# A change to a kernel

A Trainium2 kernel in raw Bass. Each change is traced through the code before it is run; then its result is given, and at the end why.

## The inputs

From the reference program:

~~~python
D_MODEL = 1024
BATCH = 1
SEQ = 512
DEPTH = 1
D_MIX = D_MODEL
D_LRU = D_MIX // 2
D_CONV = D_MIX - D_LRU
LRU_HEADS = 8
LRU_HEAD_DIM = D_LRU // LRU_HEADS
LRU_CONV_WIDTH = 4
LRU_C = 8.0
LRU_A_MIN = 0.9
LRU_A_MAX = 0.999
CONV_GROUPS = 8
CONV_GROUP_DIM = D_CONV // CONV_GROUPS
CONF_KERNEL = 31
PEER_HEADS = 8
PEER_N_KEYS = 128
PEER_N_EXPERTS = PEER_N_KEYS ** 2
PEER_D_QUERY = 256
PEER_HALF = PEER_D_QUERY // 2
PEER_TOPK = 16
PEER_BLOCK = 128
EPS = 1e-6
DEPTH_2 = 2
N_A_LAYERS = DEPTH_2 // 2
N_B_LAYERS = DEPTH_2 - N_A_LAYERS
MEM_TOKENS = 256
D_FF = 2816
HEAD_DIM = 64
MEM_HEADS = 4
MEM_WIDTH = MEM_HEADS * HEAD_DIM
MLSTM_HEADS = 4
MLSTM_HEAD_DIM = 192
MLSTM_WIDTH = MLSTM_HEADS * MLSTM_HEAD_DIM
MLSTM_CHUNK = 128
CONV_WIDTH = 4
DILATED_GROUPS = ((128, 1), (512, 4), (2048, 16))
HEADS_PER_GROUP = 4
N_DIL_HEADS = HEADS_PER_GROUP * len(DILATED_GROUPS)
DIL_WIDTH = N_DIL_HEADS * HEAD_DIM
A_IN_WIDTH = 4 * MLSTM_WIDTH + 2 * MLSTM_HEADS + MEM_WIDTH
def setup_inputs(seed=0):
    out = dict(first_inputs(seed))
    for name, value in second_inputs(seed + 1).items():
        if name != "x":
            out[name + "_2"] = value
    return out
def setup_inputs(seed=0):
    import zlib
    import numpy as np
    out = dict(_drawn_inputs(seed))
    spreads = {}
    factors = {'lru_b_rg': 6.167,
     'lru_b_ig': 5.49,
     'beta_lru': 3.066,
     'beta_conv': 2.846,
     'ffn1_norm_2': 4.884,
     'ffn2_norm_2': 5.554,
     'mix_norm_2': 4.38,
     'mem_norm_2': 8.0,
     'mem_q_norm_2': 8.0,
     'mem_k_norm_2': 8.0,
     'a_h_norm_2': 5.69,
     'b_q_norm_2': 8.0,
     'kv_norm_2': 8.0,
     'kv_k_norm_2': 8.0,
     'rel_bias_2': 3.005}
    for name, (base, spread) in spreads.items():
        noise = np.random.default_rng([zlib.crc32(name.encode()), seed]).standard_normal(out[name].shape)
        drawn = base * np.exp(spread * noise) if base else spread * noise
        out[name] = __import__('jax').numpy.asarray(drawn.astype(out[name].dtype))
    for name, factor in factors.items():
        out[name] = (out[name] * factor).astype(out[name].dtype)
    return out
~~~

## The kernel

This version passes the check below. Parts that the changes do not touch are left out, as marked.

~~~python
import itertools
from contextlib import ExitStack
import concourse.bass as bass
import numpy as np
from concourse import mybir
FP = mybir.dt.float32
FR = mybir.dt.float32r
HF = mybir.dt.float16
U32 = mybir.dt.uint32
ALU = mybir.AluOpType
ACT = mybir.ActivationFunctionType
AX = mybir.AxisListType.X
P = 128
T = 512
D = 1024
DC = D // P
TT = T // P
# ... lines 18 to 22 left out
HEADS, KEYS, TOPK = 8, 128, 16
HP = 2 * HEADS
# ... lines 25 to 27 left out
FC = FF // P
MEM_T, MEM_HEADS, HD = 256, 4, 64
LAYERS = 2
# ... lines 31 to 35 left out
DIL_HEADS, DIL_PER_GROUP = 12, 4
DIL_W = DIL_HEADS * HD
DILATIONS = ((128, 1), (512, 4), (2048, 16))
BUCKETS, MAX_DISTANCE = 32, 2048
# ... lines 40 to 46 left out
SLOTS = 4
PANEL = DC * P
# ... lines 49 to 54 left out
    at = 0
# ... lines 56 to 65 left out
IDENT, ONES, BLOCK, COUNT = 0, P, 2 * P, 3 * P
CONST_COLUMNS = 4 * P
TOEP = T + P
# ... lines 69 to 77 left out
        self.sum = self.tensor("residual_squares", T)
        self.square = self.tensor("square", 2, T)
        self.const = self.tensor("constants", CONST_COLUMNS)
        self.vec = self.tensor("vectors", VEC_COLUMNS)
        self.banks = ctx.enter_context(nc.psum_tensor("banks", [P, 8, T], FP))
        self.bank = [self.banks[:, b, :] for b in range(8)]
# ... lines 84 to 96 left out
        self.eps = EPS
        self.hidden = self.sem("hidden_ready")
        self.vector_order = Order(self.sem("vector_order"))
# ... lines 100 to 102 left out
    def sem(self, name):
        if name not in self.sems:
            self.sems[name] = self.ctx.enter_context(self.nc.semaphore(name))
            self.reached[name] = 0
        return self.sems[name]
    def v(self, name, column=0):
        at = VEC[name] + column
        return self.vec[:, at:at + 1]
class Space:
    def __init__(self, m, ctx, name, floats):
        self.m, self.floats, self.at = m, floats, 0
        m.spaces += 1
        self.region = m.tensor(f"{name}_space{m.spaces}", floats, ctx=ctx)
    def cut(self, at, *dims):
        n = int(np.prod(dims))
        assert at + n <= self.floats, (at, dims)
        flat = self.region[:, at:at + n]
        if len(dims) == 1:
            return flat
        if len(dims) == 2:
            return flat.rearrange("p (a b) -> p a b", a=dims[0])
        return flat.rearrange("p (a b c) -> p a b c", a=dims[0], b=dims[1])
    def take(self, *dims):
        view = self.cut(self.at, *dims)
        self.at += int(np.prod(dims))
        return view
class Scratch:
    def __init__(self, space, at):
        self.space, self.at = space, at
    def cut(self, at, *dims):
        return self.space.cut(self.at + at, *dims)
class Count:
    def __init__(self, m, name, total):
        self.sem, self.base = m.sem(name), m.reached[name] if name in m.reached else 0
        m.reached[name] = self.base + total
class Order:
    def __init__(self, sem):
        self.sem, self.n = sem, 0
    def step(self, eng, ins):
        ins.then_inc(self.sem, 1)
        self.n += 1
        eng.wait_ge(self.sem, self.n)
# ... lines 145 to 152 left out
def load_panel(m, sp, p, s, source, width=PANEL):
# ... lines 154 to 167 left out
def split_low(m, pool, n, widths=(PANEL,)):
    first = m.panels
    body = len(widths) * SLOTS if len(widths) > 1 else SLOTS
    with pool.Fori(0, n // body) as i:
        for k in range(body):
            s, width = k % SLOTS, widths[k % len(widths)]
            split_low_panel(m, pool, i * body + (first + k), s, width)
def split_low_panel(m, pool, p, s, width=PANEL):
    for ready, done, at in ((m.half_high, m.half_low, slice(0, HALF)), (m.high, m.low, slice(HALF, width))):
        pool.wait_ge(ready, p + 1)
        m.nc.gpsimd.tensor_tensor(m.w_lo[:, s % PARTS, at], m.ring[:, s, at], m.w_hi[:, s % PARTS, at].bitcast(FP),
                                  ALU.subtract).then_inc(done, 1)
def part_products(m, pe, at, out, s, chunks, hi, lo, first, last, ready=None):
# ... lines 181 to 195 left out
        ins = m.nc.tensor.matmul(out, w_lo, hi(c), start=False, stop=(last and c == chunks - 1))
# ... lines 197 to 211 left out
    first, fill0 = m.panels, m.fills // SLOTS
# ... lines 213 to 221 left out
    sq = m.sum if c == 0 else m.square[:, c % 2, :]
# ... lines 223 to 245 left out
        def _(pe):
            pe.sem_inc(m.used, PARTS)
            pe.sem_inc(m.half_used, PARTS)
            pe.sem_inc(m.hidden, 2)
            for b in range(SLOTS):
                pe.sem_inc(m.bank_free[b], 1)
def rms(m, src, dst, gain, chunks, width, scratch=None, residual=False):
    nc = m.nc
    sums = 1 if residual else chunks
    squared = Count(m, "norm_squared", 0 if residual else chunks)
    summed = Count(m, "norm_summed", sums)
    rooted = Count(m, "norm_rooted", 1)
    scaled = Count(m, "norm_scaled", chunks)
# ... lines 259 to 261 left out
        space = scratch or Space(m, ctx, "norm", 10 * width)
        sq, out = space.cut(0, 4, width), space.cut(0, 8, width)
        root, inv = space.cut(8 * width, width), space.cut(9 * width, width)
# ... lines 265 to 281 left out
            def _(pe):
                if residual:
                    nc.tensor.matmul(total[:, 0:width], m.const[:, ONES:ONES + P], m.sum[:, :],
                                     start=True, stop=True).then_inc(summed.sem, 1)
                for c in range(0 if residual else chunks):
                    pe.wait_ge(squared.sem, squared.base + c + 1)
                    nc.tensor.matmul(total[:, 0:width], m.const[:, ONES:ONES + P], sq[:, c % 4, :],
                                     start=(c == 0), stop=(c == chunks - 1)).then_inc(summed.sem, 1)
            @block.gpsimd
            def _(pool):
                if not callable(dst):
                    input_low(m, pool, nc.gpsimd, range(0, chunks, 2), lambda c: out[:, c, :], dst, high)
# ... lines 294 to 322 left out
    def __init__(self, m):
        self.m = m
        self.summed = Count(m, "scale_summed", 1)
        self.rooted = Count(m, "scale_rooted", 1)
# ... lines 327 to 340 left out
    def __init__(self, m, gain, hi, lo):
        self.m, self.gain, self.hi, self.lo = m, gain, hi, lo
        self.fresh = Count(m, "residual_fresh", DC)
        self.high = Count(m, "next_high", DC)
# ... lines 345 to 350 left out
    def split_low(self, dve, c):
        dve.wait_ge(self.high.sem, self.high.base + c + 1)
        self.m.nc.vector.scalar_tensor_tensor(out=self.lo(c), in0=self.m.x[:, c, :], scalar=self.gain(c),
                                              in1=self.hi(c).bitcast(FP), op0=ALU.mult, op1=ALU.subtract)
# ... lines 355 to 362 left out
    first, turn0 = m.panels, m.panels // SLOTS
    with nc.Block() as block:
        @block.sync
        def _(sp):
            weight_panels(m, sp, dram, DC, ahead)
        @block.gpsimd
        def _(pool):
            split_low(m, pool, DC)
        @block.scalar
        def _(act):
            for c in range(DC):
                split_next(m, act, turn0 + c // SLOTS, c % SLOTS)
                if then and c:
                    then.split_high(act, c - 1)
            if then:
                then.split_high(act, DC - 1)
        @block.tensor
        def _(pe):
            panel_products(m, pe, DC)
# ... lines 382 to 399 left out
        space = Space(m, ctx, "hybrid", 29904)
# ... lines 401 to 417 left out
def hybrid_branches(m, io, space, ahead, then):
    nc = m.nc
    C4 = LRU_C4
    take = space.take
# ... lines 422 to 428 left out
    root = take(2 * C4, T)
# ... lines 430 to 435 left out
    sq = take(C4, T)
# ... lines 437 to 439 left out
    inv = decay
    part = root[:, C4:C4 + 2, :]
    V = m.v
# ... lines 443 to 446 left out
    first, out_first = m.panels, m.panels + 4 * C4
# ... lines 448 to 452 left out
    side = m.sem("mix_side_loaded")
# ... lines 454 to 456 left out
    scale = RowScale(m)
    scaled = m.sem("mix_in_scaled")
# ... lines 459 to 469 left out
    squared = m.sem("gln_squared")
    summed = m.sem("gln_summed")
    rooted = m.sem("gln_rooted")
    normed = m.sem("gln_scaled")
# ... lines 474 to 483 left out
        def _(sp):
            sp.dma_start(gate_w, io["lru_gates"]).then_inc(side, 16)
            weight_panels(m, sp, io["w_in"], IN, panels_ahead(io["w_out"]))
            m.panels += IN
            weight_panels(m, sp, io["w_out"], OUT, ahead)
            m.panels -= IN
            sp.wait_ge(side, 16)
        @block.gpsimd
        def _(pool):
            split_low(m, pool, IN)
            pool.wait_ge(loaded, 32)
            for k in range(PE_TAPS):
                if k >= DIAGS:
                    pool.wait_ge(diag_used, k - DIAGS + 1)
                nc.gpsimd.tensor_scalar(diag[:, k % DIAGS, :], m.const[:, IDENT:IDENT + P],
                                        V("conf_w", k), None, ALU.mult).then_inc(diag_ready, 1)
            m.panels += IN
            split_low(m, pool, OUT)
            m.panels -= IN
# ... lines 503 to 859 left out
GATHERED = 128
DENSE = T - GATHERED
COPIES = P // GATHERED
# ... lines 863 to 867 left out
PARKED = (ROUTE_PANELS + SPREAD_PANELS + LATE_PANELS) // EXPERT_GROUP
ROWS = 4
# ... lines 870 to 872 left out
def panels_ahead(dram, at=0, widths=(PANEL,) * SLOTS):
# ... lines 874 to 881 left out
def route(m, io, found):
    nc = m.nc
    first = m.panels
    u_first = first + HP
    U = ROUTE_PANELS
    side = m.sem("route_keys_loaded")
    q_ready = m.sem("route_q_ready")
    s_done = m.sem("route_scores_done")
    scale = RowScale(m)
# ... lines 891 to 895 left out
    stored = [m.sem(f"parked_stored{s}") for s in range(SLOTS)]
    NEVER = -3.0e38
    with ExitStack() as ctx:
        space = Space(m, ctx, "route", 26112 - SLOTS * GATHERED)
        take = space.take
        q = take(HP, T)
        keys = take(HP, KEYS)
# ... lines 903 to 906 left out
        hot = s2.rearrange("p (h a) (b k) -> p (h a b) k", a=1, k=TOPK)
# ... lines 908 to 919 left out
            def _(sp):
                sp.dma_start(keys, io["keys"]).then_inc(side, 16)
                weight_panels(m, sp, io["w_q"], HP, panels_ahead(io["experts"]))
                with sp.Fori(0, U // SLOTS) as i:
                    for k in range(SLOTS):
                        load_panel(m, sp, i * SLOTS + (u_first + SLOTS + k), k, panel(io["experts"], i * SLOTS + SLOTS + k))
                        sp.wait_ge(activated, i * SLOTS + k + 1)
                        sp.dma_start(panel(io["parked"], i * SLOTS + k, DENSE), buffers[:, k, :]).then_inc(stored[k], 16)
                sp.wait_ge(side, 16)
            @block.gpsimd
            def _(pool):
                for k in range(SLOTS):
                    pool.sem_inc(stored[k], 16)
                split_low(m, pool, HP + U)
# ... lines 934 to 1037 left out
def spread_gates(m, io, found, picked):
    nc = m.nc
    first, turn0, fill0 = m.panels, m.panels // SLOTS, m.fills // SLOTS
    U0 = ROUTE_PANELS
    U = SPREAD_PANELS
# ... lines 1043 to 1048 left out
    stored = [m.sem(f"parked_stored{s}") for s in range(SLOTS)]
    rows_ready = m.sem("spread_rows_ready")
    done = m.sem("spread_products")
# ... lines 1052 to 1060 left out
    with ExitStack() as ctx:
        space = Space(m, ctx, "spread", 2 * KEYS * SPREAD_T + SLOTS * DENSE + TT * HEADS + KEYS)
# ... lines 1063 to 1079 left out
        with nc.Block() as block:
            @block.vector
            def _(dve):
# ... lines 1083 to 1090 left out
                own = found[0:GATHERED, 0, :]
# ... lines 1092 to 1124 left out
            def _(pool):
                for h in range(2):
                    pool.sem_inc(gate_stored[h], 16)
                split_low(m, pool, U)
# ... lines 1129 to 1223 left out
class Picked:
    def __init__(self, m, ctx):
        self.expert = m.tensor("picked_experts", PICKS, dt=U32, ctx=ctx)
        self.gate = m.tensor("picked_gates", PICKS, ctx=ctx)
# ... lines 1228 to 1240 left out
        self.copied = m.sem("picked_copied")
# ... lines 1242 to 1252 left out
def use_rows(m, dve, picked, step):
    for k in range(PICKS):
        halves = picked.rows[:, k % ROWS, :].rearrange("p (w a n) -> p w a n", w=2, a=2)
# ... lines 1256 to 1274 left out
def parked_experts(m, io, picked):
    nc = m.nc
    E = EXPERT_GROUP
    U = LATE_PANELS
    U0 = ROUTE_PANELS + SPREAD_PANELS
    u_first, u_turn = m.panels, (m.panels - U0) // SLOTS
    first, turn0, fill0 = m.panels + U, (m.panels + U) // SLOTS, (m.fills + U) // SLOTS
    N = PARKED * E
    activated = m.sem("parked_activated")
    stored = [m.sem(f"parked_stored{s}") for s in range(SLOTS)]
# ... lines 1285 to 1289 left out
    with ExitStack() as ctx:
        space = Space(m, ctx, "parked", 2 * E * DENSE + (2 + SLOTS) * DENSE)
# ... lines 1292 to 1308 left out
        with nc.Block() as block:
            @block.sync
            def _(sp):
# ... lines 1312 to 1319 left out
                def load(g, c):
                    load_panel(m, sp, g * E + (first + SLOTS + c), c % SLOTS, panel(io["experts"], g * E + (N + SLOTS + c)))
# ... lines 1322 to 1342 left out
            def _(pool):
                pool.wait_ge(picked.turned, 1)
                for k in range(U + N):
                    split_low_panel(m, pool, u_first + k, k % SLOTS)
                    fetch_rows(m, pool, io, picked, k)
            @block.scalar
            def _(act):
                for k in range(U):
                    activate(m, act, buffers, (u_first + k) // SLOTS, k % SLOTS, u_turn, activated, stored)
                    weigh_rows(m, act, picked, k)
                for k in range(N):
                    split_next(m, act, turn0 + k // SLOTS, k % SLOTS)
                    weigh_rows(m, act, picked, U + k)
# ... lines 1356 to 1374 left out
            def _(dve):
# ... lines 1376 to 1380 left out
                own = lambda part: part[:, :, 0:GATHERED].bitcast(FP).unsqueeze(2).to_broadcast([P, DC, COPIES, GATHERED])
# ... lines 1382 to 1406 left out
def experts(m, io, picked, ahead):
# ... lines 1408 to 1410 left out
    first, turn0, fill0 = m.panels, m.panels // SLOTS, m.fills // SLOTS
# ... lines 1412 to 1418 left out
    with ExitStack() as ctx:
        space = Space(m, ctx, "experts", E * DENSE + (SLOTS + 2) * DENSE)
# ... lines 1421 to 1429 left out
        squared = m.sem("expert_squared")
# ... lines 1431 to 1457 left out
            def _(pool):
                for k in range(GROUPS * 2 * E):
                    split_low_panel(m, pool, first + k, k % SLOTS)
                    fetch_rows(m, pool, io, picked, step0 + k)
# ... lines 1462 to 1574 left out
class NormedScale:
    def __init__(self, m):
        self.m = m
        self.summed = Count(m, "normed_summed", 2)
        self.outer = Count(m, "normed_outer", 1)
        self.rooted = Count(m, "normed_rooted", 2)
    def sums(self, pe):
        m = self.m
        for bank, total in ((m.bank[6], m.sum[:, :]), (m.bank[7], m.square[:, 0, :])):
            m.nc.tensor.matmul(bank[:, :], m.const[:, ONES:ONES + P], total, start=True, stop=True)\
                .then_inc(self.summed.sem, 1)
    def root(self, act):
# ... lines 1587 to 1593 left out
        m, vec, order = self.m, self.m.nc.vector, self.m.vector_order
# ... lines 1595 to 1597 left out
        vec.scalar_tensor_tensor(out=total, in0=m.bank[7][:, :], scalar=1.0 / D, in1=total, op0=ALU.mult, op1=ALU.add)\
# ... lines 1599 to 1606 left out
def swiglu(m, gate_w, up_w, down_w, ahead, source, scale=RowScale, then=None, in_place=False):
    nc = m.nc
    run = m.panels
    first, turn0, fill0 = m.panels, m.panels // SLOTS, m.fills // SLOTS
    down, down_fill0 = first + 2 * FC, fill0 + 2 * FC // SLOTS
    DOWN = 3 * DC
    scaled = Count(m, "hidden_scaled", FC)
# ... lines 1614 to 1617 left out
    scale = scale and scale(m)
    stored = m.sem("result_stored")
    result = Count(m, "result_ready", 0 if then else DC)
    INSIDE = DC if in_place else 0
    with ExitStack() as ctx:
# ... lines 1623 to 1625 left out
        at = lambda t, f: t[:, bass.ds(f, 1), :].rearrange("p o t -> p (o t)")
        def place(f):
            return (m.n_hi[:, f, :], m.n_lo[:, f, :]) if f < INSIDE else (hi[:, f - INSIDE, :], lo[:, f - INSIDE, :])
        with nc.Block() as block:
# ... lines 1630 to 1646 left out
            def _(pool):
                split_low(m, pool, 2 * FC)
                m.panels += 2 * FC
                split_low(m, pool, DOWN, DOWN_WIDTHS)
                m.panels -= 2 * FC
# ... lines 1652 to 1685 left out
            def _(dve):
# ... lines 1687 to 1714 left out
                for c in range(DC):
# ... lines 1716 to 1724 left out
                    dve.sem_inc(m.bank_free[c % 4], 1)
# ... lines 1726 to 1729 left out
def head_rms(m, src, dst, gain, chunks, width, scratch):
    nc = m.nc
    sq = scratch.cut(0, 4, width)
    root = scratch.cut(4 * width, 4, width)
    squared = Count(m, "head_squared", chunks)
    summed = Count(m, "head_summed", chunks)
    rooted = Count(m, "head_rooted", chunks)
    scaled = Count(m, "head_scaled", chunks)
    with nc.Block() as block:
        @block.scalar
        def _(act):
            def roots(c):
                act.wait_ge(summed.sem, summed.base + c + 1)
                nc.scalar.activation(root[:, c % 4, :], m.bank[4 + c % 4][:, 0:width], ACT.Sqrt, bias=m.eps,
                                     scale=1.0 / HD).then_inc(rooted.sem, 1)
            for c in range(chunks):
                if c >= 4:
                    act.wait_ge(scaled.sem, scaled.base + c - 3)
                nc.scalar.activation(sq[:, c % 4, :], src(c), ACT.Square).then_inc(squared.sem, 1)
                if c >= 1:
                    roots(c - 1)
            roots(chunks - 1)
        @block.tensor
        def _(pe):
            for c in range(chunks):
                pe.wait_ge(squared.sem, squared.base + c + 1)
                if c >= 4:
                    pe.wait_ge(rooted.sem, rooted.base + c - 3)
                nc.tensor.matmul(m.bank[4 + c % 4][:, 0:width], m.const[:, BLOCK:BLOCK + P], sq[:, c % 4, :],
                                 start=True, stop=True).then_inc(summed.sem, 1)
        @block.vector
        def _(dve):
            for c in range(chunks):
                dve.wait_ge(rooted.sem, rooted.base + c + 1)
                m.vector_order.step(dve, nc.vector.reciprocal(root[:, c % 4, :], root[:, c % 4, :]))
                nc.vector.scalar_tensor_tensor(out=dst(c), in0=src(c), scalar=gain(c), in1=root[:, c % 4, :],
                                               op0=ALU.mult, op1=ALU.mult).then_inc(scaled.sem, 1)
def memory_keys_values(m, io, contexts):
    nc = m.nc
# ... lines 1769 to 1827 stand in the diff
        self.scale = scale or (lambda t: ATT_SCALE)
        self.q, self.k, self.value, self.span = q, k, value, span
        self.bias, self.group, self.chunk, self.off = bias, group, chunk, off
def memory_heads(q, memory, first_group, first_chunk, scale=None):
    keys, values = memory
    heads = []
    for h in range(MEM_HEADS):
        c, off = h // 2, HD * (h % 2)
        heads.append(Head(q=lambda t, c=c, off=off: q[off:off + HD, c, t * P:(t + 1) * P],
                          k=lambda a, b, c=c, off=off: keys[off:off + HD, c, a * P:b * P],
                          value=lambda s, h=h: values[:, s, h * HD:(h + 1) * HD],
                          span=lambda t: (0, MEM_T // P), bias=None, group=first_group + h,
                          chunk=first_chunk + c, off=off, scale=scale and scale(h)))
    return heads
def attention(m, heads, space, bunches):
    nc = m.nc
    H = len(heads)
    units = [(t, bunch) for t in range(TT) for bunch in bunches]
    U = len(units)
    at = [0] + list(itertools.accumulate(len(bunch) for _, bunch in units))
    N = at[U]
# ... lines 1849 to 1857 left out
    W = max(len(bunch) for bunch in bunches)
    top, negtop = space.take(4, W), space.take(4, W)
    den, inv = space.take(4, W), space.take(4, W)
    s_done = Count(m, "att_scores_done", N)
    s_read = Count(m, "att_scores_read", N)
    top_ready = Count(m, "att_top_ready", U)
    exp_done = Count(m, "att_exp_done", U)
    p_ready = Count(m, "att_weights_ready", N)
    turned = Count(m, "att_weights_turned", N)
# ... lines 1867 to 1870 left out
    def own(bunch):
# ... lines 1872 to 1885 left out
    with nc.Block() as block:
# ... lines 1887 to 1925 left out
        def _(dve):
            order = m.vector_order
            def read(g):
# ... lines 1929 to 2008 left out
SECOND_SEL, SECOND_MASK = 0, ML_HEADS * P
SECOND_HOT = SECOND_MASK + P
SECOND_COLUMNS = SECOND_HOT + TOEP
def turn_values(m, pe, act, values_t, values, chunks, turned, read):
    for j in range(chunks):
        bank = m.bank[4 + j % 4]
# ... lines 2015 to 2027 left out
    at = {0: 0, 1: P, 2: 5 * HD, 3: 7 * HD, 4: 9 * HD, 5: 12 * HD}
    return at[full], at[c] + p0
def turn_value(m, pe, act, values_t, values, c, turned, read):
    bank = m.bank[4 + c % 4]
# ... lines 2032 to 2040 left out
        at = value_columns(0 if c == 1 else 2)[1]
        m.nc.scalar.activation(values[:, :, at:at + HD], src[:, :, 0:HD], ACT.Copy)
        ins = m.nc.scalar.activation(values[:, :, at + P:at + P + HD], src[:, :, HD:P], ACT.Copy)
    else:
        at = value_columns(ML_FULL.index(c))[0]
        ins = m.nc.scalar.activation(values[:, :, at:at + P], src, ACT.Copy)
    ins.then_inc(read.sem, 1)
def mlstm_cell(m, io, memory, space, ahead):
    nc = m.nc
    take = space.take
    PAD = T + 4
    QK = 2 * ML_CHUNKS
    C = ML_CHUNKS
# ... lines 2054 to 2064 left out
    second = take(SECOND_HOT)
# ... lines 2066 to 2069 left out
    root = [space.cut(values_t_at + TT * T + T, T), space.cut(C * T + TT * T + T, T)]
    cell = space.cut(0, C, T)
    sq = m.square
    neg_m = [rows[:, h, :] for h in range(ML_HEADS)]
    guard = [rows[:, ML_HEADS + h, :] for h in range(ML_HEADS)]
    first, fill0 = m.panels, m.fills // SLOTS
    side = m.sem("ml_side_loaded")
# ... lines 2077 to 2093 left out
    scale = RowScale(m)
# ... lines 2095 to 2097 left out
        def _(sp):
            sp.dma_start(second, io["second"][:, 0:SECOND_HOT]).then_inc(side, 16)
            weight_panels(m, sp, io["a_w_in"], IN, ahead)
            sp.wait_ge(side, 16)
        @block.gpsimd
        def _(pool):
            split_low(m, pool, IN)
# ... lines 2105 to 2245 left out
                    ins = vec.scalar_tensor_tensor(out=qm[:, k, :], in0=qm[:, k, :], scalar=m.v("mem_q", 0),
                                                   in1=qm_root[:, k, :], op0=ALU.mult, op1=ALU.mult)
# ... lines 2248 to 2258 left out
    summed = m.sem("ml_cell_sums")
    squared = m.sem("ml_squared")
# ... lines 2261 to 2263 left out
    rooted = m.sem("ml_norm_rooted")
    scaled = m.sem("ml_scaled")
# ... lines 2266 to 2270 left out
    with nc.Block() as block:
# ... lines 2272 to 2310 left out
        def _(pool):
            def low(c):
                pool.wait_ge(high, c + 1)
                nc.gpsimd.tensor_tensor(m.n_lo[:, c, :], cell[:, c, :], m.n_hi[:, c, :].bitcast(FP), ALU.subtract)
            for h in range(H):
                if h >= 2:
                    pool.wait_ge(exps, (h - 1) * TT)
                nc.gpsimd.tensor_tensor(sets[h % 2][1], neg_m[h].rearrange("p (s t) -> p s t", s=TT),
                                        mask.unsqueeze(1).to_broadcast([P, TT, P]), ALU.add).then_inc(negated, 1)
            for c in range(4):
                low(c)
        @block.scalar
        def _(act):
            def exponents(h):
                w, diag = sets[h % 2]
                act.wait_ge(negated, h + 1)
                for sb in range(TT):
                    bias = ccol[:, sb, h:h + 1]
# ... lines 2329 to 2338 left out
            def norm_root(h):
                act.wait_ge(total, h + 1)
                if h >= 2:
                    act.wait_ge(scaled, h - 1)
                nc.scalar.activation(root[h % 2], m.bank[3][:, :], ACT.Sqrt, scale=1.0 / ML_HD).then_inc(rooted, 1)
            def highs(h):
                act.wait_ge(scaled, h + 1)
                for c in closes[h]:
                    nc.scalar.activation(m.n_hi[:, c, :], cell[:, c, :], ACT.Copy).then_inc(high, 1)
# ... lines 2348 to 2362 left out
        def _(dve):
# ... lines 2364 to 2372 left out
            def pieces(h):
                c, p0 = ML_HALF[h]
                return ((ML_FULL[h], slice(0, P)), (c, slice(p0, p0 + HD)))
            def close(h):
                p1 = HD - ML_HALF[h][1]
                rest = slice(p1, p1 + HD)
                dve.wait_ge(squared, 2 * h + 2)
                vec.scalar_tensor_tensor(out=sq[rest, 1, :], in0=sq[rest, 1, :], scalar=3 * EPS, in1=guard[h][rest, :],
# ... lines 2381 to 2386 left out
            def finish(h):
                dve.wait_ge(rooted, h + 1)
                order.step(dve, vec.reciprocal(root[h % 2], root[h % 2]))
                dve.wait_ge(gated, h + 1)
                for i, (c, at) in enumerate(pieces(h)):
                    ins = vec.tensor_tensor(cell[at, c, :], cell[at, c, :], root[h % 2][at, :], ALU.mult)
                ins.then_inc(scaled, 1)
            weigh(0)
            for h in range(H):
                if h:
                    close(h - 1)
                if h + 1 < H:
                    weigh(h + 1)
                if h:
                    finish(h - 1)
            close(H - 1)
            finish(H - 1)
            for c in (4, 5):
                dve.wait_ge(high, c + 1)
# ... lines 2406 to 2441 stand in the diff
    N = 2 * K6
    first, fill0 = m.panels, m.fills // SLOTS
    keys, values = kept.take(K6, T), kept.take(TT, DIL_W)
    scale = RowScale(m)
    evac = Count(m, "projection_evacuated", N)
    v_turned = Count(m, "values_turned", K6)
    v_read = Count(m, "values_turned_read", K6)
    squared, summed = Count(m, "head_squared", K6), Count(m, "head_summed", K6)
    rooted, scaled = Count(m, "head_rooted", K6), Count(m, "head_scaled", K6)
# ... lines 2451 to 2473 stand in the diff
                for j in range(N):
# ... lines 2475 to 2489 stand in the diff
                pe.wait_ge(rooted.sem, rooted.base + K6)
                turn_values(m, pe, None, values_t, values, K6, v_turned, v_read)
            @block.scalar
            def _(act):
# ... lines 2494 to 2501 stand in the diff
                        c = j - 1
                        act.wait_ge(evac.sem, evac.base + c + 1)
                        if c >= 4:
                            act.wait_ge(summed.sem, summed.base + c - 3)
                        nc.scalar.activation(sq[:, c % 4, :], keys[:, c, :], ACT.Square).then_inc(squared.sem, 1)
                    if j in ROOT_AT:
                        c = ROOT_AT.index(j)
                        act.wait_ge(summed.sem, summed.base + c + 1)
                        if c >= 4:
                            act.wait_ge(scaled.sem, scaled.base + c - 3)
                        nc.scalar.activation(root[:, c % 4, :], m.bank[4 + c % 4][:, :], ACT.Sqrt, bias=m.eps,
                                             scale=1.0 / HD).then_inc(rooted.sem, 1)
                turn_values(m, None, act, values_t, values, K6, v_turned, v_read)
            @block.vector
            def _(dve):
                order, vec = m.vector_order, nc.vector
                dve.sem_inc(then.fresh.sem, DC)
                scale.inverse(dve)
                for j in range(N):
                    out = keys[:, j, :] if j < K6 else values_t[:, j - K6, :]
                    dve.wait_ge(m.used, used_count(first + j))
                    order.step(dve, vec.tensor_tensor(out, m.bank[j % 4][:, :], m.sum[:, :], ALU.mult))
                    dve.sem_inc(m.bank_free[j % 4], 1)
                    dve.sem_inc(evac.sem, 1)
                    if j < DC:
                        then.split_low(dve, j)
                    if j in FINISH_AT:
                        c = FINISH_AT.index(j)
                        dve.wait_ge(rooted.sem, rooted.base + c + 1)
                        order.step(dve, vec.reciprocal(root[:, c % 4, :], root[:, c % 4, :]))
                        vec.scalar_tensor_tensor(out=keys[:, c, :], in0=keys[:, c, :], scalar=m.v("kv_k"),
                                                 in1=root[:, c % 4, :], op0=ALU.mult, op1=ALU.mult)\
                           .then_inc(scaled.sem, 1)
        m.panels += N
        m.fills += N
    return keys, values
def dilated_layer(m, io, shared, memory):
    with ExitStack() as ctx:
        space = Space(m, ctx, "dilated", 22688)
        dilated_attention(m, io, shared, memory, space, panels_ahead(io["b_w_out"]))
def dilated_attention(m, io, shared, memory, space, ahead):
    nc = m.nc
    K6 = DIL_W // P
    keys, values = shared
    q = space.take(DC, T)
    bias = [space.take(2 * P if h < DIL_PER_GROUP else T) for h in range(DIL_HEADS)]
    inv = space.take(TT, 2 * DC)
    sq = space.cut(space.at, DC, T)
    first, fill0 = m.panels, m.fills // SLOTS
    spread = m.sem("dil_bias_spread")
    evac = Count(m, "head_scaled", DC)
    squared, summed = Count(m, "head_squared", DC), Count(m, "head_summed", DC)
    rooted = Count(m, "head_rooted", 1)
    halves = m.const[:, BLOCK:BLOCK + P].rearrange("p (b a) -> p b a", b=2)[:, :, 0]
    scratch = io["bias_lines"]
    scale = RowScale(m)
    with nc.Block() as block:
        @block.sync
        def _(sp):
            for h in range(DIL_HEADS):
                n = 2 * P if h < DIL_PER_GROUP else T
                sp.dma_start(bias[h], bass.AP(scratch.tensor, h * P * TOEP + P - 1 + T - n, [[TOEP - 1, P], [1, n]]))\
                    .then_inc(spread, 16)
            weight_panels(m, sp, io["b_w_q"], DC, ahead)
            sp.wait_ge(spread, 16 * DIL_HEADS)
        @block.gpsimd
        def _(pool):
            split_low(m, pool, DC)
        @block.tensor
        def _(pe):
            def head_sums(c):
                pe.wait_ge(squared.sem, squared.base + c + 1)
                for t in range(TT):
                    ins = nc.tensor.matmul(m.bank[6][:, 2 * (t * DC + c):2 * (t * DC + c) + 2], sq[:, c, t * P:(t + 1) * P],
                                           halves, start=True, stop=True)
# ... lines 2577 to 2588 left out
        def _(act):
# ... lines 2590 to 2599 left out
            nc.scalar.activation(inv.rearrange("p t h -> p (t h)"), m.bank[6][:, 0:TT * 2 * DC], ACT.Sqrt,
                                 bias=m.eps, scale=1.0 / HD).then_inc(rooted.sem, 1)
# ... lines 2602 to 2618 left out
    for h in range(DIL_HEADS):
        c, off, g = h // 2, HD * (h % 2), h // DIL_PER_GROUP
        span = (lambda t: (max(t - 1, 0), t + 1)) if g == 0 else (lambda t: (0, t + 1))
        heads.append(Head(
# ... lines 2623 to 2625 left out
            bias=lambda t, h=h, span=span: bias[h][:, (span(t)[0] - t - 1) * P:],
# ... lines 2627 to 2670 left out
        feed_forward(m, io, 2, 1, (), source=source, in_place=True)
# ... lines 2672 to 2687 left out
        m.io = io
# ... lines 2689 to 2728 left out
    io = {"constants": constants(), "second": second_constants()}
    vec = np.zeros((P, VEC_COLUMNS), np.float32)
    def put(name, cols):
        vec[:cols.shape[0], VEC[name]:VEC[name] + cols.shape[1]] = cols
    for name, key in (("mix_g", "mix_norm_g"), ("ffn_g", "ffn_norm_g"), ("final_g", "final_norm_g"),
                      ("ffn1_g", "ffn1_norm_2"), ("ffn2_g", "ffn2_norm_2"), ("mix2_g", "mix_norm_2"),
                      ("mem_g", "mem_norm_2"), ("kv_g", "kv_norm_2"), ("lru_w", "lru_conv_w"),
                      ("lru_b", "lru_conv_b"), ("b_rg", "lru_b_rg"), ("b_ig", "lru_b_ig"),
                      ("lam", "lru_lambda"), ("conf_b", "conf_conv_b"), ("conf_g", "conf_norm_g"),
                      ("conf_nb", "conf_norm_b"), ("beta_lru", "beta_lru"), ("beta_conv", "beta_conv"),
# ... lines 2739 to 2793 left out
def build(nc, shapes):
# ... lines 2795 to 2800 left out
    io["bias_lines"] = nc.dram_tensor("dilated_bias_lines", (DIL_HEADS, P, TOEP), FP).ap()
# ... lines 2802 to 2811 left out
~~~

## The check

Each version is built for the chip and then run in the instruction-level simulator with its race detector on. The run must end, and the outputs must be finite and agree with the reference within bounds. A version can fail by a data race, a semaphore race, a deadlock, NaN or inf, wrong values, a read of memory that it has not written, or a refusal by the build. The simulator fills memory that was never written with NaN and refuses most reads of bytes that still belong to an earlier tile.

## Change 1, to the kernel above

~~~diff
--- before.py
+++ after.py
@@ -1769,59 +1769,155 @@
     kept = [Space(m, ctx, "memory", 4 * MEM_T) for ctx in reversed(contexts)][::-1]
     keys = [space.take(2, MEM_T) for space in kept]
     values = [space.take(2, MEM_T) for space in kept]
+    K = BUCKETS + len(DILATIONS)
+    NEAR = T - 2 * P
+    from_column = [NEAR if h < DIL_PER_GROUP else 0 for h in range(DIL_HEADS)]
     mem_loaded = m.sem("memory_loaded")
     w_loaded = [m.sem(f"memory_weights_loaded{i}") for i in range(LAYERS)]
-    again = m.sem("memory_scaled")
+    side = m.sem("dil_side_loaded")
+    table_ready = m.sem("dil_table_ready")
+    drawn = m.sem("dil_line_products")
+    copied = m.sem("dil_line_read")
+    copied_far = m.sem("dil_far_line_read")
+    stored = m.sem("dil_line_stored")
+    squared, summed = m.sem("memory_squared"), m.sem("memory_summed")
+    rooted, scaled = m.sem("memory_rooted"), m.sem("memory_scaled")
     done = m.sem("memory_products")
     read = m.sem("memory_read")
+    key_squared, key_summed = Count(m, "head_squared", 2 * LAYERS), Count(m, "head_summed", 2 * LAYERS)
+    key_rooted = Count(m, "head_rooted", 2 * LAYERS)
+    SUM_AFTER, SQUARE_AFTER = 6, 3
+    key = lambda c: keys[c // 2][:, c % 2, :]
     with ExitStack() as own:
-        scratch = Space(m, own, "memory_norm", 10 * MEM_T)
-        space = Space(m, own, "memory_inputs", (1 + LAYERS) * DC * MEM_T + LAYERS * DC * 2 * MEM_HEADS * HD)
+        space = Space(m, own, "memory_inputs", 28000)
         mem = space.take(DC, MEM_T)
         normed = [space.take(DC, MEM_T) for _ in range(LAYERS)]
         w = [space.take(DC, 2 * MEM_HEADS * HD) for _ in range(LAYERS)]
+        sq = space.take(DC, MEM_T)
+        key_sq, key_root = sq[:, 0:4, :], sq[:, 4:8, :]
+        root = space.take(MEM_T)
+        hot, table, every = space.take(TOEP), space.take(DIL_HEADS), space.take(DIL_HEADS, P)
+        lines = [space.take(TOEP - at) for at in from_column]
+        def halves(h):
+            if from_column[h]:
+                return ((0, slice(NEAR, TOEP)),)
+            return ((0, slice(0, TOEP // 2)), (1, slice(TOEP // 2, TOEP)))
+        def copies(h):
+            return sum(len(halves(k)) for k in range(h))
+        def lines_copied(eng, h):
+            eng.wait_ge(copied, h + 1)
+            if h >= DIL_PER_GROUP:
+                eng.wait_ge(copied_far, h + 1 - DIL_PER_GROUP)
         with nc.Block() as block:
             @block.sync
             def _(sp):
+                sp.dma_start(hot[0:K, :], io["second"][0:K, SECOND_HOT:SECOND_COLUMNS]).then_inc(side, 16)
+                sp.dma_start(table[0:K, :], io["rel_bias"]).then_inc(side, 16)
                 sp.dma_start(mem, io["mem"]).then_inc(mem_loaded, 16)
                 for i in range(LAYERS):
                     sp.dma_start(w[i], io["w_mem_kv"][i]).then_inc(w_loaded[i], 16)
-                sp.wait_ge(mem_loaded, 16)
-        rms(m, lambda c: mem[:, c, :], lambda c: normed[0][:, c, :], lambda c: m.v("mem_g", c), DC, MEM_T, scratch)
-        inv = scratch.cut(9 * MEM_T, MEM_T)
-        with nc.Block() as block:
-            @block.vector
-            def _(dve):
-                for key, query in ((m.v("kv_k"), m.v("b_q")), (m.v("mem_k", 1), m.v("mem_q", 1))):
-                    nc.vector.tensor_tensor(key, key, query, ALU.mult)
-                for c in range(DC):
-                    nc.vector.scalar_tensor_tensor(out=normed[1][:, c, :], in0=mem[:, c, :], scalar=m.v("mem_g", DC + c),
-                                                   in1=inv, op0=ALU.mult, op1=ALU.mult).then_inc(again, 1)
+                for h in range(DIL_HEADS):
+                    lines_copied(sp, h)
+                    sp.dma_start(io["bias_lines"][h, :, from_column[h]:TOEP], lines[h]).then_inc(stored, 16)
+                sp.wait_ge(stored, 16 * DIL_HEADS)
             @block.tensor
             def _(pe):
+                pe.wait_ge(side, 32)
+                pe.wait_ge(table_ready, 1)
+                for h in range(DIL_HEADS):
+                    if h >= 2:
+                        lines_copied(pe, h - 2)
+                    for b, at in halves(h):
+                        nc.tensor.matmul(m.bank[2 * (h % 2) + b][:, 0:at.stop - at.start], every[0:K, h, :], hot[0:K, at],
+                                         start=True, stop=True).then_inc(drawn, 1)
+                    if h == SUM_AFTER:
+                        for c in range(DC):
+                            pe.wait_ge(squared, c + 1)
+                            ins = nc.tensor.matmul(m.bank[7][:, 0:MEM_T], m.const[:, ONES:ONES + P], sq[:, c, :],
+                                                   start=(c == 0), stop=(c == DC - 1))
+                        ins.then_inc(summed, 1)
+                def key_sum(c):
+                    pe.wait_ge(key_squared.sem, key_squared.base + c + 1)
+                    nc.tensor.matmul(m.bank[c][:, 0:MEM_T], m.const[:, BLOCK:BLOCK + P], key_sq[:, c, :],
+                                     start=True, stop=True).then_inc(key_summed.sem, 1)
+                lines_copied(pe, DIL_HEADS - 1)
                 for i in range(LAYERS):
                     pe.wait_ge(w_loaded[i], 16)
-                    if i:
-                        pe.wait_ge(again, DC)
                     for j in range(4):
                         if i:
                             pe.wait_ge(read, j + 1)
                         for c in range(DC):
+                            if j == 0:
+                                pe.wait_ge(scaled, i * DC + c + 1)
                             if j < 2:
                                 lhs, rhs = w[i][:, c, j * P:(j + 1) * P], normed[i][:, c, :]
                             else:
                                 lhs, rhs = normed[i][:, c, (j - 2) * P:(j - 1) * P], w[i][:, c, 2 * P:4 * P]
                             ins = nc.tensor.matmul(m.bank[4 + j][:, 0:MEM_T], lhs, rhs, start=(c == 0), stop=(c == DC - 1))
                         ins.then_inc(done, 1)
+                        if j >= 2:
+                            key_sum(2 * i + j - 2)
             @block.scalar
             def _(act):
+                def line(h):
+                    b, at = halves(h)[0]
+                    act.wait_ge(drawn, copies(h) + 1)
+                    nc.scalar.activation(lines[h][:, 0:at.stop - at.start], m.bank[2 * (h % 2)][:, 0:at.stop - at.start],
+                                         ACT.Copy).then_inc(copied, 1)
+                for h in range(DIL_HEADS):
+                    line(h)
+                    if h == SQUARE_AFTER:
+                        act.wait_ge(mem_loaded, 16)
+                        for c in range(DC):
+                            nc.scalar.activation(sq[:, c, :], mem[:, c, :], ACT.Square).then_inc(squared, 1)
+                    if h == SUM_AFTER + 1:
+                        act.wait_ge(summed, 1)
+                        nc.scalar.activation(root, m.bank[7][:, 0:MEM_T], ACT.Sqrt, bias=m.eps, scale=1.0 / D)\
+                          .then_inc(rooted, 1)
+                def key_rooting(c):
+                    act.wait_ge(key_summed.sem, key_summed.base + c + 1)
+                    nc.scalar.activation(key_root[:, c, :], m.bank[c][:, 0:MEM_T], ACT.Sqrt, bias=m.eps,
+                                         scale=1.0 / HD).then_inc(key_rooted.sem, 1)
                 for k in range(4 * LAYERS):
                     i, j = divmod(k, 4)
                     act.wait_ge(done, k + 1)
                     dst = keys[i][:, j, :] if j < 2 else values[i][:, j - 2, :]
                     nc.scalar.activation(dst, m.bank[4 + j][:, 0:MEM_T], ACT.Copy).then_inc(read, 1)
-        head_rms(m, lambda c: keys[c // 2][:, c % 2, :], lambda c: keys[c // 2][:, c % 2, :],
-                 lambda c: m.v("mem_k", c // 2), 2 * LAYERS, MEM_T, scratch)
+                    if j < 2:
+                        act.wait_ge(read, k + 1)
+                        nc.scalar.activation(key_sq[:, 2 * i + j, :], key(2 * i + j), ACT.Square)\
+                          .then_inc(key_squared.sem, 1)
+                    if j == 3:
+                        key_rooting(2 * i)
+                        key_rooting(2 * i + 1)
+            @block.vector
+            def _(dve):
+                order, vec = m.vector_order, nc.vector
+                for k, query in ((m.v("kv_k"), m.v("b_q")), (m.v("mem_k", 1), m.v("mem_q", 1))):
+                    vec.tensor_tensor(k, k, query, ALU.mult)
+                dve.wait_ge(side, 32)
+                vec.tensor_copy(every[0:K], table[0:K, :].unsqueeze(2).to_broadcast([K, DIL_HEADS, P])).then_inc(table_ready, 1)
+                def line(h):
+                    for b, at in halves(h)[1:]:
+                        dve.wait_ge(drawn, copies(h) + 2)
+                        order.step(dve, vec.tensor_copy(lines[h][:, at], m.bank[2 * (h % 2) + b][:, 0:at.stop - at.start]))
+                        dve.sem_inc(copied_far, 1)
+                for h in range(DIL_HEADS):
+                    line(h)
+                    if h == SUM_AFTER + 2:
+                        dve.wait_ge(rooted, 1)
+                        order.step(dve, vec.reciprocal(root, root))
+                        for c in range(DC):
+                            vec.scalar_tensor_tensor(out=normed[0][:, c, :], in0=mem[:, c, :], scalar=m.v("mem_g", c),
+                                                     in1=root, op0=ALU.mult, op1=ALU.mult).then_inc(scaled, 1)
+                for c in range(DC):
+                    vec.scalar_tensor_tensor(out=normed[1][:, c, :], in0=mem[:, c, :], scalar=m.v("mem_g", DC + c),
+                                             in1=root, op0=ALU.mult, op1=ALU.mult).then_inc(scaled, 1)
+                for c in range(2 * LAYERS):
+                    dve.wait_ge(key_rooted.sem, key_rooted.base + c + 1)
+                    order.step(dve, vec.reciprocal(key_root[:, c, :], key_root[:, c, :]))
+                    vec.scalar_tensor_tensor(out=key(c), in0=key(c), scalar=m.v("mem_k", c // 2), in1=key_root[:, c, :],
+                                             op0=ALU.mult, op1=ALU.mult)
     return list(zip(keys, values))
 class Head:
     def __init__(self, q, k, value, span, bias, group, chunk, off, scale=None):
@@ -2406,36 +2502,6 @@
                 vec.tensor_tensor(m.n_lo[:, c, :], cell[:, c, :], m.n_hi[:, c, :].bitcast(FP), ALU.subtract)
     space.at = values_at
     attention(m, memory_heads(qm, memory, 0, C), space, [[0, 1], [2, 3]])
-class BiasLines:
-    def __init__(self, m, io, space):
-        self.m, self.io, self.K = m, io, BUCKETS + len(DILATIONS)
-        self.hot, self.table = space.take(TOEP), space.take(DIL_HEADS)
-        self.line = space.take(TOEP)
-        self.side = m.sem("dil_side_loaded")
-        self.done = m.sem("dil_line_products")
-        self.copied = m.sem("dil_line_read")
-        self.stored = m.sem("dil_line_stored")
-    def load(self, sp):
-        sp.dma_start(self.hot[0:self.K, :], self.io["second"][0:self.K, SECOND_HOT:SECOND_COLUMNS]).then_inc(self.side, 16)
-        sp.dma_start(self.table[0:self.K, :], self.io["rel_bias"]).then_inc(self.side, 16)
-    def products(self, pe):
-        pe.wait_ge(self.side, 32)
-        for j in range(2):
-            self.m.nc.tensor.matmul(self.m.bank[4 + j][0:DIL_HEADS, 0:TOEP // 2], self.table[0:self.K, :],
-                                    self.hot[0:self.K, j * TOEP // 2:(j + 1) * TOEP // 2], start=True, stop=True)\
-                .then_inc(self.done, 1)
-    def read(self, act):
-        for j in range(2):
-            act.wait_ge(self.done, j + 1)
-            self.m.nc.scalar.activation(self.line[0:DIL_HEADS, j * TOEP // 2:(j + 1) * TOEP // 2],
-                                        self.m.bank[4 + j][0:DIL_HEADS, 0:TOEP // 2], ACT.Copy).then_inc(self.copied, 1)
-    def store(self, pool, h):
-        if h == 0:
-            pool.wait_ge(self.copied, 2)
-        pool.dma_start(self.io["bias_lines"][h:h + 1], self.line[h:h + 1, :].unsqueeze(1).to_broadcast([1, P, TOEP]))\
-            .then_inc(self.stored, 16)
-    def landed(self, pool):
-        pool.wait_ge(self.stored, 16 * DIL_HEADS)
 def shared_keys_values(m, io, ahead, kept, source, then):
     nc = m.nc
     K6 = DIL_W // P
@@ -2451,23 +2517,15 @@
     hi, lo = source
     SUM_AT, ROOT_AT, FINISH_AT = (2, 3, 4, 5, 7, 8), (3, 4, 5, 6, 8, 9), (4, 5, 7, 8, 10, 11)
     with ExitStack() as own:
-        space = Space(m, own, "kv", 14 * T + 2 * TOEP + DIL_HEADS)
+        space = Space(m, own, "kv", 14 * T)
         values_t, sq, root = space.take(K6, T), space.take(4, T), space.take(4, T)
-        lines = BiasLines(m, io, space)
         with nc.Block() as block:
             @block.sync
             def _(sp):
-                lines.load(sp)
                 weight_panels(m, sp, io["w_kv"], N, ahead)
             @block.gpsimd
             def _(pool):
-                for j in range(N):
-                    split_low_panel(m, pool, first + j, j % SLOTS)
-                    if j == 0:
-                        lines.store(pool, 0)
-                    if j < N - 1:
-                        lines.store(pool, j + 1)
-                lines.landed(pool)
+                split_low(m, pool, N)
             @block.tensor
             def _(pe):
                 scale.sums(pe)
@@ -2475,15 +2533,11 @@
                     s = j % SLOTS
                     pe.wait_ge(m.bank_free[s], j // SLOTS + fill0 + 1)
                     part_products(m, pe, low_count(first + j), m.bank[s], s, DC, hi, lo, True, True).then_inc(m.used, 1)
-                    if j == 0:
-                        lines.products(pe)
                     if j in SUM_AT:
                         c = SUM_AT.index(j)
                         pe.wait_ge(squared.sem, squared.base + c + 1)
                         if c >= 4:
                             pe.wait_ge(rooted.sem, rooted.base + c - 3)
-                        if c == 0:
-                            pe.wait_ge(lines.copied, 2)
                         nc.tensor.matmul(m.bank[4 + c % 4][:, :], m.const[:, BLOCK:BLOCK + P], sq[:, c % 4, :],
                                          start=True, stop=True).then_inc(summed.sem, 1)
                 pe.wait_ge(evac.sem, evac.base + N)
@@ -2494,8 +2548,6 @@
                 scale.root(act)
                 for j in range(N):
                     split_next(m, act, first // SLOTS + j // SLOTS, j % SLOTS)
-                    if j == 0:
-                        lines.read(act)
                     if j < DC:
                         then.split_high(act, j)
                     if 1 <= j <= K6:
~~~

### Trace

1. Diff, hunk by hunk.
 - Hunk 1, `memory_keys_values`: the `rms` and `head_rms` calls go, and one block now does the memory norm, the bias lines, the products and the key norms. It uses a 28000-float space, banks 0-3 (lines, later key sums) and 4-7 (products; 7 also the norm sum). New names are `dil_table_ready`, `dil_far_line_read`, `memory_squared`, `memory_summed` and `memory_rooted`; the Counts `head_squared`, `head_summed` and `head_rooted` grow by 4.
 - Hunk 2: `BiasLines` is removed.
 - Hunk 3: the kv space loses `2 * TOEP + DIL_HEADS`, and the gpsimd body becomes `split_low(m, pool, N)`.
 - Hunks 4 and 5: line products, the wait on `lines.copied`, and `lines.read` leave the kv block.

2. Space. TOEP = 640 and NEAR = 256, so four lines of 384 and eight of 640 make 6656 floats. In order: mem 2048, normed 4096, w 8192, sq 2048, root 256, hot 640, table 12, every 1536, lines 6656. The sum is 25484, below 28000, so `cut`'s assert holds. With the two kept memory spaces (1024 each), 30048 floats are live above the fixed tensors. Known fixed tensors include const 512, sum 512 and square 1024; the sizes of several others and VEC_COLUMNS are left out. The total cannot be formed. The hybrid space alone is 29904 floats, so the new peak is of that same order; some risk remains.

3. Inputs of the line products. Is `every` written before the first read? `dve.wait_ge(side, 32)` covers both DMAs at their full count, then `tensor_copy` fills `every[0:K]` with [35, 12, 128] and increments `table_ready`. PE waits `side` 32 and `table_ready` 1. The matmul reads `every[0:K, h, :]` and `hot[0:K, at]`, 35 partitions from partition 0, and writes 128 partitions by 384 or 320 columns. That fits a bank of 512 fp32, as the Trainium skill's PSUM page requires. Rows above 35 are never read.

4. Line banks and counts. Heads 0-3 make one product each and heads 4-11 two, so `copies(4)` = 4, `copies(8)` = 12 and `copies(11)` = 18, for a total of 20. At h=0 PE writes bank 0; ACT waits drawn 1. At h=4 it writes banks 0 and 1; ACT waits 5 and DVE waits 6. At h=11 it writes banks 2 and 3; ACT waits 19 and DVE waits 20. Only PE increments `drawn`, and matmuls complete in program order on the TensorE page.
 Reuse: h=6 waits `copied` 5 and `copied_far` 1, which are exactly head 4's two reads. h=11 waits 10 and 6, which are head 9's. h=4 waits only `copied` 3; bank 1 has no earlier user in this block, and head 2 only used bank 0. ACT and DVE read different banks of a pair. `copied_far` is incremented after `order.step` has waited for the copy itself.

5. Do the four compute queues wait in a circle? ACT runs lines 0-3, waits `mem_loaded`, squares eight chunks, then runs lines 4 to 7. PE needs `copied` 5 before head 6, which ACT reaches after the squares, and then waits `squared` 8, already on its way. ACT at h=7 issues line 7, then waits `summed`, posted by PE before head 7's product. DVE takes line 8 and then waits `rooted`. Head 8's product needs head 6's copies only (`copied` 7, `copied_far` 3), so it does not depend on `rooted`. Head 9 needs `copied_far` 4, which line 7 gave before. Head 11 needs line 9, after DVE's normalizing, and nothing in that normalizing waits on head 11. SP posts all loads before its first line wait. No cycle.

6. Norm. ACT's squares, PE's sum in bank 7, ACT's root and DVE's reciprocal are chained by `squared`, `summed`, `rooted` and `order.step`. DVE reads `mem` without waiting on `mem_loaded`. `rooted` follows `summed`, `summed` follows `squared` 8, and ACT posted those after waiting `mem_loaded` 16, so the chain covers it. `scaled` counts 8 for normed[0] and 8 for normed[1]; PE waits `i * DC + c + 1`, so 1 first and 16 last. Later products of the same i read chunks already covered.
 Bank 7 is next written by product j=3 of i=0, after `scaled` 8 and so after ACT's Sqrt read it.

7. `key_sq` and `key_root` alias `sq`. Could ACT overwrite a square that PE still reads? ACT writes `key_sq[:, 0, :]` after `done` 1, and it waited `summed` long before. That wait follows the last matmul over `sq`, and closes both aliases.

8. Products and key sums, i=0. After products 0 and 1, ACT copies keys, waits its own `read`, squares into `key_sq` and posts `key_squared` 1, 2. PE finishes j=2, posts `done` 3, then waits `key_squared` base+1 and writes bank 0; after j=3 it writes bank 1. ACT evacuates k=3 on `done` 4 and only then waits `key_summed` 1 and 2. Neither engine needs the other's later item.
 For i=1, j=0 waits `read` 1 and j=3 waits `read` 4, so each bank 4-7 is evacuated before reuse; the key sums use banks 2 and 3. Banks 0-3 are free of lines by `lines_copied(pe, DIL_HEADS - 1)`: `copied` 12 and `copied_far` 8. DVE updates `key(c)` after `key_rooted`, which follows ACT's square through PE, so the in-place write has no reader left.

9. Gains. `m.v("mem_k", 1)` is multiplied by DVE at the start with no wait, then read as a scalar at c=2. The Trainium skill warns that a scalar written by the DVE instruction just before can be stale. Here many instructions intervene, several with completed `order.step` waits, and the Vector page calls its queue strict FIFO. The first `key(c)` operation also directly follows such a waited reciprocal. No stale read.

10. DRAM lines. The near store writes columns 256 to 639 only. Are columns 0 to 255 read? The dilated load has n=256, offset 383, row step 639: partition p reads columns 383-p to 638-p of row p. The minimum is 256 at p=127, the maximum 638. Far heads read from offset 127, so 0 to 638, and both halves (0:320, 320:640) are written. Each of the 128 rows carries the same line because `every` repeats the table column, matching the removed broadcast store. SP waits `stored` 192, so all twelve have landed.

11. Semaphore bookkeeping. Each `head_squared`, `head_summed` and `head_rooted` Count adds 4, and 4 increments occur. `head_scaled` is neither declared nor incremented here, so later bases stay consistent; the same holds for the `norm_*` names. Five added names; the total in use is left out.

12. The kv block. N = 12 and body = 4 give `Fori` 3 trips: panels first+0..3, +4..7, +8..11 with slot k, the same twelve calls as the old loop. Does bank 4 at c=0 lose its protection with the wait on `lines.copied`? Its earlier writer was the removed line product. `squared` follows `evac`, which follows `scale.inverse`, so a RowScale read is behind it as well. No remaining printed line of the kv block names `lines`, and `14 * T` is exactly 6T + 4T + 4T.

13. End of the memory block. The last DVE key operation posts no semaphore. The join at the end of `nc.Block()` is builder code that is not printed, so it is not a basis for a fault.

14. Weighing. No printed line yields a certain failure. The riskiest new access is the near-line load of partly written DRAM rows, closed by the column range 256 to 638. Next come the `sq` aliases, closed by `act.wait_ge(summed, 1)`. What is left is the unformed SBUF total of step 2, a refusal by the build if it is exceeded. The forecast is a pass.

Verdict before the run: it passes the check (chance of passing: 80 in 100).

### Result

The version passed the check. It also gave the right result on a Trainium2 chip.

## Why change 1 passed

A near version failed with a semaphore race:

~~~text
SemaphoreRace: DVE (I-12866) increments semaphore 211:dil_line_read from 5 to 6 and is not ordered after SP (I-12625)'s wait for it >= 4, which can be met by Activation (I-12797) (incremented it to 4) and also by this update: on hardware the wait may pass after either.
~~~

From that version to this one:

~~~diff
--- before.py
+++ after.py
@@ -1779,4 +1779,5 @@
     drawn = m.sem("dil_line_products")
     copied = m.sem("dil_line_read")
+    copied_far = m.sem("dil_far_line_read")
     stored = m.sem("dil_line_stored")
     squared, summed = m.sem("memory_squared"), m.sem("memory_summed")
@@ -1804,4 +1805,8 @@
         def copies(h):
             return sum(len(halves(k)) for k in range(h))
+        def lines_copied(eng, h):
+            eng.wait_ge(copied, h + 1)
+            if h >= DIL_PER_GROUP:
+                eng.wait_ge(copied_far, h + 1 - DIL_PER_GROUP)
         with nc.Block() as block:
             @block.sync
@@ -1813,5 +1818,5 @@
                     sp.dma_start(w[i], io["w_mem_kv"][i]).then_inc(w_loaded[i], 16)
                 for h in range(DIL_HEADS):
-                    sp.wait_ge(copied, copies(h + 1))
+                    lines_copied(sp, h)
                     sp.dma_start(io["bias_lines"][h, :, from_column[h]:TOEP], lines[h]).then_inc(stored, 16)
                 sp.wait_ge(stored, 16 * DIL_HEADS)
@@ -1822,5 +1827,5 @@
                 for h in range(DIL_HEADS):
                     if h >= 2:
-                        pe.wait_ge(copied, copies(h - 1))
+                        lines_copied(pe, h - 2)
                     for b, at in halves(h):
                         nc.tensor.matmul(m.bank[2 * (h % 2) + b][:, 0:at.stop - at.start], every[0:K, h, :], hot[0:K, at],
@@ -1836,5 +1841,5 @@
                     nc.tensor.matmul(m.bank[c][:, 0:MEM_T], m.const[:, BLOCK:BLOCK + P], key_sq[:, c, :],
                                      start=True, stop=True).then_inc(key_summed.sem, 1)
-                pe.wait_ge(copied, copies(DIL_HEADS))
+                lines_copied(pe, DIL_HEADS - 1)
                 for i in range(LAYERS):
                     pe.wait_ge(w_loaded[i], 16)
@@ -1897,5 +1902,5 @@
                         dve.wait_ge(drawn, copies(h) + 2)
                         order.step(dve, vec.tensor_copy(lines[h][:, at], m.bank[2 * (h % 2) + b][:, 0:at.stop - at.start]))
-                        dve.sem_inc(copied, 1)
+                        dve.sem_inc(copied_far, 1)
                 for h in range(DIL_HEADS):
                     line(h)
~~~

The place most easily broken is the count that tells SP and PE a bias line has been copied, because ACT copies the first half of a far head and DVE the second. It holds because each engine has its own semaphore: `.then_inc(copied, 1)` on ACT only, `dve.sem_inc(copied_far, 1)` on DVE only, and `lines_copied` waits for both. Each count is therefore reached in one engine's queue order, so a value names exact copies.

The near version sent both increments to `copied` and SP waited `copies(h + 1)`. For h=3 that is 4, the wait of SP (I-12625). Activation (I-12797) raised it to 4; DVE (I-12866) raised it from 5 to 6. Nothing orders DVE's copy of head 4 after ACT's copy of head 3: PE's head 4 product waited only `copies(3)`, which is 3, and DVE waits only `drawn` 6. DVE's increment could therefore be the fourth, and SP would store `lines[3]` before ACT had filled it. That order was not run.

The deciding rule comes from the message: a wait must not be open to an increment that it did not count and that is ordered neither after the wait nor after the increments that it counted. The split semaphores also keep PE's bank reuse sound, by `lines_copied(pe, h - 2)` and `lines_copied(pe, DIL_HEADS - 1)`. In the new memory block every other semaphore is incremented by one engine only, or by DMAs that are waited for to their full count.

The trace in hindsight. The forecast was right. Step 4 decided it: it recounts `copied` 5 with `copied_far` 1 for head 6, and 10 with 6 for head 11, and both agree with `lines_copied`. It does not state that each of the two has a single incrementing engine, which is the point that the near version broke.

Step 5 is false in "the four compute queues": the printed block has three, tensor, scalar and vector, plus SP. The strict FIFO of the VectorE queue, which step 9 uses, stands on the PSUM and TensorE pages.

Step 2 left the SBUF total open and step 11 the number of semaphores in use; the pass settles that both fit. Step 12's remark on the RowScale read rests on left-out lines. Step 13 left the join at the block's end unproved from the printed code.

To carry over. Where a change splits one copy between two engines, check that each semaphore wait on it can be met only by one engine's increments that are ordered among themselves, and otherwise that each increment the wait does not count is ordered after the wait or after the increments that it counts.
